# Transformer block: adaptive norms, gated linear and local attention, routed experts

A Trainium2 kernel in raw Bass, and a series of changes to it. Each change is traced through the code, then its result is given.

One sequence of 1024 tokens is worked through in eight tiles of 128, by one program per engine, and named semaphores order the programs. In the gated linear attention, four passes `u` walk the tiles: the tensor engine writes scores to `PS` banks 1 and 5, outputs to banks 2 and 3 and state products to banks 4 and 6, while the vector engine carries the state `S`. After local attention, the output projection and a top-4 router over 32 experts, the token slots are sorted into blocks of 128 rows, `total` blocks at run time. Per block, Pool gathers rows through `IX` into `XG`, the tensor engine transposes and multiplies, the vector and scalar engines form the gated halves in `AB`, and the scalar engine stores `YS` to `y_dram`. At the end Pool gathers the expert rows through `SLI` into `YR` for the weighted sum.

## The inputs

The reference program's inputs, by name, type and shape:

~~~text
x: float32 [1, 1024, 1024]
c: float32 [1, 1024]
w_ada: float32 [1, 1024, 6144]
b_ada: float32 [1, 6144]
g_pre_mix: float32 [1, 1024]
g_post_mix: float32 [1, 1024]
w_in: float32 [1, 1024, 2336]
w_gk_fwd: float32 [1, 16, 256]
b_gk_fwd: float32 [1, 256]
w_gk_bwd: float32 [1, 16, 256]
b_gk_bwd: float32 [1, 256]
g_gla_out: float32 [1, 128]
attn_sink: float32 [1, 8]
w_out: float32 [1, 1024, 1024]
g_pre_ffn: float32 [1, 1024]
g_post_ffn: float32 [1, 1024]
w_router: float32 [1, 1024, 32]
b_router: float32 [1, 32]
w_gate_up: float32 [1, 32, 1024, 2048]
b_gate_up: float32 [1, 32, 2048]
w_down: float32 [1, 32, 1024, 1024]
b_down: float32 [1, 32, 1024]
~~~

## The kernel

This version passes the check below. Parts that the changes do not touch are left out, as marked.

~~~python
from contextlib import ExitStack
import numpy as np
import concourse.bass as bass
from concourse import mybir
P = 128
D = 1024
SEQ = 1024
NT = SEQ // P
KD = D // P
HEADS, DK, DV, RANK = 4, 64, 128, 16
CHUNK = 64
NCH = SEQ // CHUNK
QH, KVH, HD = 8, 2, 64
ROT = HD // 4
HALF = ROT // 2
THETA = 500000.0
NE, TOPK, FF = 32, 4, 1024
BLK = P
MAXB = SEQ * TOPK // BLK + NE
EPS = 1e-6
LIMIT, ALPHA = 7.0, 1.702
NEG = -1e30
# ... lines 23 to 25 left out
ALU = mybir.AluOpType
ACT = mybir.ActivationFunctionType
AX = mybir.AxisListType
C_Q, C_K, C_V, C_G, C_LR, C_AQ, C_AK = 0, 256, 512, 1024, 1536, 1568, 2080
def rotary_table():
    inv = (np.float32(THETA) ** (np.float32(-2.0) * np.arange(HALF, dtype=np.float32) / np.float32(ROT))).astype(np.float32)
    ang = (np.arange(SEQ, dtype=np.float32)[:, None] * inv[None, :]).astype(np.float32)
    t = np.stack([np.cos(ang), np.sin(ang)]).astype(np.float32)
    return np.ascontiguousarray(t.reshape(2, NT, P, HALF).transpose(2, 0, 1, 3).reshape(P, 2 * NT * HALF))
def block_kernel(nc, x, c, w_ada, b_ada, g_pre_mix, g_post_mix, w_in, w_gk_fwd, b_gk_fwd, w_gk_bwd, b_gk_bwd,
# ... lines 36 to 38 left out
    with ctx:
        def sb(name, shape, dt=F32):
            return ctx.enter_context(nc.sbuf_tensor(name, shape, dt))
        def sem(name):
            return ctx.enter_context(nc.semaphore(name))
        ctx.enter_context(nc.allow_non_contiguous_dma(reason="small index and vector loads"))
        h2_dram = nc.dram_tensor("h2_rows", [SEQ, D], F32, kind="Internal").ap()
        tok_dram = nc.dram_tensor("slot_token", [(MAXB + 1) * BLK, 1], I32, kind="Internal").ap()
        y_dram = nc.dram_tensor("expert_rows", [MAXB * BLK, D], F32, kind="Internal").ap()
        rot_dram = nc.inline_tensor(rotary_table(), name="rotary_table")
        rot_dram = rot_dram.ap() if hasattr(rot_dram, "ap") else rot_dram
        W = sb("W", [P, 24576])
        X = sb("X", [P, NT, D])
        R = sb("R", [P, 12288])
        hT = W[:, 0:8192].rearrange("p (k s) -> p k s", k=KD)
        gbc = W[:, 0:4096].rearrange("p (g d) -> p g d", g=4)
        ada_ring = W[:, 8192:16384].rearrange("p (r n) -> p r n", r=4)
        AQ = W[:, 8192:12288].rearrange("p (t n) -> p t n", t=NT)
        AKV = W[:, 12288:14336].rearrange("p (t n) -> p t n", t=NT)
        LR = W[0:RANK, 14336:16384].rearrange("p (b s) -> p b s", b=2)
        win_ring = W[:, 16384:24576].rearrange("p (r k n) -> p r k n", r=2, k=KD)
        GI = W[:, 16384:24576].rearrange("p (a s) -> p a s", a=8)
        wout_sb = W[:, 16384:24576].rearrange("p (k n) -> p k n", k=KD)
        O = W[:, 0:4096].rearrange("p (t n) -> p t n", t=NT)
        QKT = R[:, 0:4096].rearrange("p (a s) -> p a s", a=4)
        V = R[:, 4096:8192].rearrange("p (t n) -> p t n", t=NT)
        GG = R[:, 8192:12288].rearrange("p (t n) -> p t n", t=NT)
# ... lines 66 to 69 left out
        OT = R[:, 0:8192].rearrange("p (k s) -> p k s", k=KD)
        kT = R[:, 8192:9216]
        qT = R[:, 9216:9728]
        SC = W[:, 4096:7168].rearrange("p (h n) -> p h n", h=QH)
# ... lines 74 to 77 left out
        XG = R[:, 0:1024]
        XT = R[:, 1024:2048].rearrange("p (k s) -> p k s", k=KD)
        AB = R[:, 2048:3072].rearrange("p (h n) -> p h n", h=2)
        AT = R[:, 3072:4096].rearrange("p (k s) -> p k s", k=KD)
        YS = R[:, 4096:5120]
        BI = R[:, 5120:7168]
        GS = R[:, 7168:8192].rearrange("p (h n) -> p h n", h=2)
        US = R[:, 8192:9216].rearrange("p (h n) -> p h n", h=2)
        SG = R[:, 9216:10240].rearrange("p (h n) -> p h n", h=2)
        YR = W[:, 0:16384].rearrange("p (r n) -> p r n", r=16)
        FO = R[:, 0:4096].rearrange("p (r n) -> p r n", r=4)
        MODR = sb("MODR", [P, 4, D])
# ... lines 90 to 113 left out
        KS = W[:, 5120:5248]
        ST = W[:, 5248:5504].rearrange("p (h n) -> p h n", h=2)
        S = W[:, 5504:5760].rearrange("p (h n) -> p h n", h=2)
        am = sb("am", [P, 6, QH])
        LG = W[:, 3584:3840].rearrange("p (t e) -> p t e", t=NT)
        M8 = sb("M8", [P, NT, 8])
        I8 = sb("I8", [P, NT, 8], U32)
        IF = sb("IF", [P, NT, TOPK])
        GT8 = sb("GT8", [P, NT, TOPK])
        gsum = sb("gsum", [P, 2, NT])
        OH = W[:, 2048:3072].rearrange("p (t k e) -> p t k e", t=NT, k=TOPK)
        OM = R[:, 11264:12288].rearrange("p (t k e) -> p t k e", t=NT, k=TOPK)
        MK = W[:, 3072:3328].rearrange("p (t e) -> p t e", t=NT)
        GM = W[:, 3840:4096].rearrange("p (t e) -> p t e", t=NT)
        GMT = R[0:NE, 10240:11264].rearrange("p (t e) -> p t e", t=NT)
        PO = W[:, 3328:3584].rearrange("p (t e) -> p t e", t=NT)
        cn = sb("cn", [P, 4, NE])
        iot = sb("iot", [P, 64])
        SL = sb("SL", [P, NT, TOPK])
        SLI = sb("SLI", [P, NT * TOPK], I32)
        TI = sb("TI", [P, NT], I32)
        EB = sb("EB", [1, MAXB])
        EBI = sb("EBI", [1, MAXB], I32)
        CEI = sb("CEI", [1, 2 * NE], I32)
        ZI = sb("ZI", [P, MAXB + 1], I32)
        IX = sb("IX", [P, 1], I32)
        bdn = R[0:NE, 11264:12288]
        PTv = [W[:, 7168:7552], W[:, 7552:7936]]
        SQ = sb("SQ", [P, D], mybir.dt.bfloat16)
        XS = W[:, 4096:5120]
        OMX = W[0:1, 0:MAXB * NE]
        PS = ctx.enter_context(nc.psum_tensor("PS", [P, 8, 512], F32))
# ... lines 146 to 256 left out
        N_SMALL = 15
        N_FILL = 16 * (MAXB - NE) // NT
        GJ = 12 + NT
# ... lines 260 to 262 left out
        def _(sp):
            small = 0
            def load(dst, src):
                nonlocal small
                sp.dma_start(dst, src).then_inc(small_in, 16)
                small += 1
# ... lines 269 to 296 left out
            for b in range(NE, MAXB, NT):
                sp.dma_start(y_dram[b * BLK:(b + NT) * BLK, :].rearrange("(t p) d -> p t d", p=P), X[:, :, :]).then_inc(fill_st, 16)
            sp.wait_ge(gl_o, 32)
            sp.dma_start(wout_sb[:, :, :], w_out[0].rearrange("(k p) n -> p k n", p=P)).then_inc(wout_in, 16)
# ... lines 301 to 333 left out
        def _(pl):
            n = 0
            def link(ins):
                nonlocal n
                n += 1
                ins.then_inc(pool, 1)
                pl.wait_ge(pool, n)
            def hold():
                pl.tensor_tensor(held[:, 0:1], mhalf[:, 0:1], mhalf[:, 1:2], ALU.mult).then_inc(held_done, 1)
            def rstd(dst, dim, ready):
                link(pl.tensor_scalar(dst, dst, 1.0 / dim, EPS, ALU.mult, ALU.add))
                pl.tensor_tensor(dst, dst, mhalf[:, 0:dst.shape[1]], ALU.pow).then_inc(ready, 1)
            link(pl.memset(acc, 0.0))
            link(pl.memset(mhalf[:, :], -0.5))
            pl.nop().then_inc(acc_zero, 1)
            link(pl.memset(ZI[:, :], 0))
            link(pl.memset(ident[:, :], 0.0))
# ... lines 351 to 366 left out
            link(pl.affine_select(out=amask[:, 2, :], in_=amask[:, 2, :], compare_op=ALU.is_ge, fill=NEG, base=0,
                                  pattern=[[-1, P]], channel_multiplier=1))
            link(pl.iota(iot[:, :], pattern=[[1, 64]], base=0, channel_multiplier=0, allow_small_or_imprecise_dtypes=True))
            link(pl.iota(TI[:, :], pattern=[[P, NT]], base=0, channel_multiplier=1))
            pl.nop().then_inc(const_done, 1)
            for t in range(NT):
                pl.wait_ge(h_ssq, t + 1)
# ... lines 374 to 376 left out
            link(pl.memset(scanm[:, 0:SEQ:CHUNK], 0.0))
            pl.nop().then_inc(scan_ready, 1)
            for t in range(NT):
                pl.wait_ge(og_ssq, t + 1)
                rstd(st[:, 48:52], DV, og_rstd)
            for t in range(NT):
                pl.wait_ge(y_ssq, t + 1)
# ... lines 384 to 388 left out
            for j in range(NT * TOPK):
                pl.indirect_dma_start(tok_dram, bass.IndirectOffsetOnAxis(ap=SLI[:, j:j + 1], axis=0),
                                      TI[:, j // TOPK:j // TOPK + 1], None).then_inc(tok_st, 16)
            pl.wait_ge(tok_st, 16 * NT * TOPK)
            for b in range(2):
                pl.wait_ge(h2_st[b], 16 * NT // 2)
            total = pl.value_load(CEI[0:1, NE:NE + 1], min_val=1, max_val=MAXB)
            with pl.Fori(0, total + 1) as i:
                pl.wait_ge(held_done, i)
                pl.wait_ge(xg_in, i * 16)
                pl.dma_start(IX[:, :], tok_dram[bass.ds(i * BLK, BLK), :]).then_inc(ix_in, 16)
                pl.wait_ge(ix_in, i * 16 + 16)
                pl.wait_ge(tx_ps, i * 2)
                hold()
                pl.indirect_dma_start(XG, None, h2_dram, bass.IndirectOffsetOnAxis(ap=IX[:, 0:1], axis=0)).then_inc(xg_in, 16)
            def final_rstd(t):
                pl.wait_ge(f_ssq, t + 1)
                rstd(st[:, 40 + t:41 + t], D, f_rstd)
            for j in range(NT * TOPK):
                if j >= 16:
                    pl.wait_ge(f_acc, j - 15)
                    if j % TOPK == 0:
                        final_rstd(j // TOPK - 4)
                if j == 0:
                    pl.wait_ge(yb_st, total * 16)
                    pl.wait_ge(dn_used[1], total)
                    pl.wait_ge(held_done, total + 1)
                    hold()
                pl.indirect_dma_start(YR[:, j % 16, :], None, y_dram, bass.IndirectOffsetOnAxis(ap=SLI[:, j:j + 1], axis=0)).then_inc(yr_in[j % 16], 16)
            for t in range(NT - 4, NT):
                final_rstd(t)
        @block.tensor
        def _(pe):
            def tr(dst, src, n=P):
                return pe.transpose(dst, src, ident[0:n, 0:n])
# ... lines 424 to 427 left out
            for n in range(12):
                if n % 4 == 0:
                    pe.wait_ge(ada_used, 8 * (n // 4) + 8)
                if n >= 6:
                    pe.wait_ge(mod_ready, n - 5)
                pe.matmul(PS[:, 1 + n % 6, :], ones[:, :], acc[:, n * 512:(n + 1) * 512], start=True, stop=True).then_inc(mod_ps, 1)
            for t in range(NT):
                pe.wait_ge(h_row, t + 1)
# ... lines 436 to 444 left out
            def freed(q):
                if GJ <= q < GJ + NT:
                    pe.wait_ge(gg_done, q - GJ + 1)
                else:
                    pe.wait_ge(pj_ev, q + 1 - (NT if q >= GJ else 0))
            def bank():
                nonlocal j
                if j >= 6:
                    freed(j - 6)
                j += 1
                return (j - 1) % 6
# ... lines 456 to 481 left out
            for u in range(4):
                p, d = divmod(u, 2)
                for s in range(2):
# ... lines 485 to 487 left out
                    pe.matmul(PS[:, 6 + s, :], wgk[:, d, p * P:(p + 1) * P], LR[:, d, s * 512:(s + 1) * 512],
                              start=True, stop=True).then_inc(z_ps, 1)
                base = 8 * u
                pe.wait_ge(gi_ready, u + 1)
                def first(i):
                    t = i if d == 0 else NT - 1 - i
                    n = base + i
                    ts = slice(t * P, (t + 1) * P)
                    if n:
                        pe.wait_ge(gl_ksr, n)
                        pe.wait_ge(gl_str, n)
                    tr(PS[:, 0, 0:P], GI[:, 3, ts]).then_inc(gl_ks, 1)
                    for h in range(2):
                        hs = slice(64 * h, 64 * h + 64)
                        m = pe.matmul(PS[:, 1 + 4 * h, 0:P], GI[hs, 1, ts], GI[hs, 0, ts], start=True, stop=True)
                    m.then_inc(gl_st, 1)
                for i in range(NT):
                    first(i)
                    t = i if d == 0 else NT - 1 - i
                    n = base + i
                    order = (0, 1) if d == 0 else (1, 0)
                    if n:
                        pe.wait_ge(gl_ev, n)
                    pe.wait_ge(gl_str, n + 1)
                    for h in range(2):
                        pe.matmul(PS[:, 2 + h, 0:P], ST[:, h, :], V[:, t, (2 * p + h) * DV:(2 * p + h + 1) * DV],
                                  start=True, stop=False, skip_group_check=True)
                    pe.wait_ge(gl_ksr, n + 1)
                    if n:
                        pe.wait_ge(gl_s, 2 * n + u + 1)
                    for q, ch in enumerate(order):
                        cs = slice(64 * ch, 64 * ch + 64)
                        for h in range(2):
                            m = pe.matmul(PS[64 * h:64 * h + 64, 4 + 2 * ch, 0:P], KS[cs, 64 * h:64 * h + 64],
                                          V[cs, t, (2 * p + h) * DV:(2 * p + h + 1) * DV], start=True, stop=True)
                        m.then_inc(gl_u, 1)
                    for q, ch in enumerate(order):
                        cs = slice(64 * ch, 64 * ch + 64)
                        pe.wait_ge(gl_s, 2 * n + u + 1 + q)
                        for h in range(2):
                            hs = slice(64 * h, 64 * h + 64)
                            m = pe.matmul(PS[cs, 2 + h, 0:P], GI[hs, 2, t * P + 64 * ch:t * P + 64 * ch + 64],
                                          S[hs, q, :], start=False, stop=True, skip_group_check=True)
                    m.then_inc(gl_o, 1)
            pe.wait_ge(gl_ev, 32)
            pe.wait_ge(rot_ready, 1)
            for t in range(NT):
# ... lines 535 to 539 left out
            for t in range(NT):
# ... lines 541 to 548 left out
                for h in range(QH):
# ... lines 550 to 554 left out
                    pe.matmul(PS[:, i % 4, 0:n], qT[gs, cc * P:(cc + 1) * P], kT[gs, lo * P:hi * P],
                              start=True, stop=True).then_inc(at_s, 1)
                for h in range(QH):
                    g = h // 4
# ... lines 559 to 566 left out
                    if h % 2 == 0 and i >= 4:
                        pe.wait_ge(at_or, i // 2 - 1)
                    ob = 6 + (i // 2) % 2
                    for b in range(hi - lo):
                        m = pe.matmul(PS[64 * (h % 2):64 * (h % 2) + 64, ob, 0:P], AKV[:, lo + b, P + g * HD:P + (g + 1) * HD],
                                      PTv[i % 2][:, b * P:(b + 1) * P],
                                      start=(b == 0), stop=(b == hi - lo - 1))
# ... lines 574 to 611 left out
            pe.wait_ge(mk_ready, 1)
            pe.matmul(PS[:, 0, 0:256], ones[:, :], MK[:, :, :].rearrange("p t e -> p (t e)"), start=True, stop=True)
            pe.matmul(PS[:, 1, 0:256], tri[:, :], MK[:, :, :].rearrange("p t e -> p (t e)"), start=True, stop=True).then_inc(po_ps, 1)
            for t in range(NT):
                m = tr(PS[0:NE, 2 + t // 4, (t % 4) * P:(t % 4 + 1) * P], GM[:, t, :])
# ... lines 617 to 619 left out
            def x_T(half, bk):
                for k in range(4):
                    m = tr(PS[:, bk, k * P:(k + 1) * P], XG[:, (4 * half + k) * P:(4 * half + k + 1) * P])
                m.then_inc(tx_ps, 1)
                return m
            total = pe.value_load(CEI[0:1, NE:NE + 1], min_val=1, max_val=MAXB)
            pe.wait_ge(xg_in, 16)
            x_T(0, 7)
            x_T(1, 6)
            with pe.Fori(0, total) as i:
                e1 = pe.value_load(EBI[0:1, bass.ds(i, 1)], min_val=1, max_val=NE)
                pe.wait_ge(tx_ready, i * 2 + 2)
                for h in range(2):
                    pe.wait_ge(gu_m, i * 2 + h)
                    for k in range(KD):
                        if h == 0 and k % 2 == 0:
                            pe.wait_ge(gu_in[k // 2], e1 * 16)
                        for a in range(2):
                            m = pe.matmul(PS[:, 2 * h + a, :], XT[:, k, :], wgu[:, k, a * FF + h * 512:a * FF + (h + 1) * 512],
                                          start=(k == 0), stop=(k == KD - 1))
                        if h == 1 and k % 2 == 1:
                            m.then_inc(gu_used[k // 2], 1)
                    if h == 0:
                        m.then_inc(gu_ps, 1)
                pe.wait_ge(ab_ready, i * 2 + 1)
                for k in range(4):
                    m = tr(PS[:, 6, k * P:(k + 1) * P], AB[:, 0, k * P:(k + 1) * P])
                m.then_inc(ta_ps, 1)
                pe.wait_ge(xg_in, i * 16 + 32)
                pe.wait_ge(ta_ready, i * 2)
                x_T(0, 7)
                pe.wait_ge(yb_rd, i)
                pe.wait_ge(ta_ready, i * 2 + 1)
                pe.wait_ge(dn_in[0], e1 * 16)
                def down(k0, k1):
                    for k in range(k0, k1):
                        for s in range(2):
                            m = pe.matmul(PS[:, 4 + s, :], AT[:, k, :], wdn[:, k, s * 512:(s + 1) * 512],
                                          start=(k == 0), stop=(k == KD - 1))
                    return m
                down(0, 2)
                x_T(1, 6)
                down(2, 4).then_inc(dn_used[0], 1)
                pe.wait_ge(ab_ready, i * 2 + 2)
                pe.wait_ge(tx_ready, i * 2 + 3)
                for k in range(4):
                    m = tr(PS[:, 7, k * P:(k + 1) * P], AB[:, 1, k * P:(k + 1) * P])
                m.then_inc(ta_ps, 1)
                pe.wait_ge(ta_ready, i * 2 + 2)
                pe.wait_ge(dn_in[1], e1 * 16)
                down(4, KD).then_inc(dn_used[1], 1)
            for t in range(NT):
                if t == 0:
                    pe.wait_ge(yb_rd, total)
                    pe.wait_ge(bdn_in, 16)
                if t >= 4:
                    pe.wait_ge(f_acc, 4 * (t - 3))
                for s in range(2):
                    m = pe.matmul(PS[:, 2 * (t % 4) + s, :], GMT[:, t, :], bdn[:, s * 512:(s + 1) * 512], start=True, stop=True)
                m.then_inc(bd_ps, 1)
        @block.scalar
        def _(a):
            n = 0
            def link(ins):
                nonlocal n
                n += 1
                ins.then_inc(act, 1)
                a.wait_ge(act, n)
            a.wait_ge(c_ready, 1)
            a.activation(cT[:, 1, :], cT[:, 0, :], ACT.Sigmoid).then_inc(silu_sig, 1)
            for t in range(NT):
# ... lines 691 to 693 left out
                link(a.activation(SQ[:, :], X[:, t, :], ACT.Square, accum_out=st[:, t:t + 1]))
                a.nop().then_inc(h_ssq, 1)
            for t in range(NT):
                for s in range(2):
# ... lines 698 to 728 left out
            for u in range(4):
# ... lines 730 to 741 left out
                for i in range(NT):
                    m = 8 * u + i
                    a.wait_ge(gl_ks, m + 1)
                    if m:
                        a.wait_ge(gl_u, 2 * m)
                    a.activation(KS[:, :], PS[:, 0, 0:P], ACT.Copy).then_inc(gl_ksr, 1)
            for b in range(2):
                a.wait_ge(at_T, b + 1)
# ... lines 750 to 770 left out
            def x1_part(t):
                a.wait_ge(x1_ready, t + 1)
                link(a.activation(SQ[:, :], X[:, t, :], ACT.Square, accum_out=st[:, 24 + t:25 + t]))
                a.nop().then_inc(x1_ssq, 1)
                for s in range(2):
                    a.wait_ge(h2_tps, 2 * t + s + 1)
                    if t:
                        a.wait_ge(lg_ps, t)
                    a.activation(h2T[:, 4 * s:4 * s + 4, :], PS[:, 4 + s, :].rearrange("p (k s) -> p k s", k=4), ACT.Copy).then_inc(h2_tr, 1)
            for t in range(NT):
                a.wait_ge(y_ps, t + 1)
                link(a.activation(SQ[:, :].rearrange("p (a n) -> p a n", a=2), PS[:, 2 * (t % 2):2 * (t % 2) + 2, :], ACT.Square,
                                  accum_out=st[:, 16 + t:17 + t]))
                a.nop().then_inc(y_ssq, 1)
                if t:
                    x1_part(t - 1)
            x1_part(NT - 1)
            a.wait_ge(g_exp, 1)
            link(a.activation(GT8[:, :, :], GT8[:, :, :], ACT.Exp))
            a.nop().then_inc(g_exp, 1)
            a.wait_ge(gmt_ps, 1)
            a.activation(GMT[:, :, :].rearrange("p (b t) s -> p b (t s)", b=2), PS[0:NE, 2:4, :], ACT.Copy).then_inc(gmt_r, 1)
            a.wait_ge(plan_ready, 1)
            total = a.value_load(CEI[0:1, NE:NE + 1], min_val=1, max_val=MAXB)
            def x_ev(half, bk, count):
                a.wait_ge(tx_ps, count)
                a.activation(XT[:, 4 * half:4 * half + 4, :], PS[:, bk, :].rearrange("p (k s) -> p k s", k=4), ACT.Copy).then_inc(tx_ready, 1)
            a.wait_ge(fill_st, N_FILL)
            x_ev(0, 7, 1)
            x_ev(1, 6, 2)
            with a.Fori(0, total) as i:
                for h in range(2):
                    a.wait_ge(gu_g, i * 2 + h + 1)
                    a.wait_ge(ab_ready, i * 2 + h)
                    a.activation(SG[:, h, :], GS[:, h, :], ACT.Sigmoid, scale=ALPHA).then_inc(gu_sig, 1)
                a.wait_ge(ta_ps, i * 2 + 1)
                a.activation(AT[:, 0:4, :], PS[:, 6, :].rearrange("p (k s) -> p k s", k=4), ACT.Copy).then_inc(ta_ready, 1)
                x_ev(0, 7, i * 2 + 3)
                x_ev(1, 6, i * 2 + 4)
                a.wait_ge(ta_ps, i * 2 + 2)
                a.activation(AT[:, 4:8, :], PS[:, 7, :].rearrange("p (k s) -> p k s", k=4), ACT.Copy).then_inc(ta_ready, 1)
                a.wait_ge(dn_used[1], i + 1)
                a.wait_ge(yb_st, i * 16)
                a.activation(YS.rearrange("p (a n) -> p a n", a=2), PS[:, 4:6, :], ACT.Copy).then_inc(yb_rd, 1)
                a.wait_ge(yb_rd, i + 1)
                a.dma_start(y_dram[bass.ds(i * BLK, BLK), :], YS).then_inc(yb_st, 16)
            for t in range(NT):
                a.wait_ge(f_acc, 4 * (t + 1))
                link(a.activation(SQ[:, :], FO[:, t % 4, :], ACT.Square, accum_out=st[:, 40 + t:41 + t]))
                a.nop().then_inc(f_ssq, 1)
        @block.vector
        def _(v):
            n = 0
            def link(ins):
                nonlocal n
                n += 1
                ins.then_inc(dve, 1)
                v.wait_ge(dve, n)
            v.wait_ge(vec_T, 1)
            link(v.tensor_copy(cT[:, 0, :], PS[:, 0, 0:KD]))
            link(v.tensor_copy(bgT[:, :], PS[:, 0, 16:20]))
            v.nop().then_inc(c_ready, 1)
            v.wait_ge(silu_sig, 1)
            link(v.tensor_tensor(cT[:, 0, :], cT[:, 0, :], cT[:, 1, :], ALU.mult))
# ... lines 835 to 863 left out
            for t in range(NT):
                j = GJ + t
                v.wait_ge(gg_sig, t + 1)
                link(v.tensor_tensor(GG[:, t, :], PS[:, j % 6, :], GG[:, t, :], ALU.mult))
                v.nop().then_inc(gg_done, 1)
                v.tensor_tensor(GG[:, t, :].rearrange("p (h n) -> p h n", h=HEADS), GG[:, t, :].rearrange("p (h n) -> p h n", h=HEADS),
                                ggla[:, :].unsqueeze(1).broadcast_to([P, HEADS, DV]), ALU.mult).then_inc(dve, 1)
                n += 1
            chv = lambda ap: ap.rearrange("p (c s) -> p c s", s=CHUNK)
            for u in range(4):
                p, d = divmod(u, 2)
# ... lines 875 to 880 left out
                link(v.scalar_tensor_tensor(out=GI[:, 5, :], in0=GI[:, 4, :], scalar=-1.0, in1=GI[:, 4, :], op0=ALU.mult, op1=ALU.max))
                v.nop().then_inc(z_exp, 1)
                v.wait_ge(z_ln, u + 1)
                link(v.scalar_tensor_tensor(out=GI[:, 7, :], in0=GI[:, 4, :], scalar=0.0, in1=GI[:, 5, :], op0=ALU.min, op1=ALU.subtract))
# ... lines 885 to 895 left out
                link(v.tensor_tensor(chv(GI[:, 6, :]), b, b[:, :, ref:ref + 1].broadcast_to([P, NCH, CHUNK]), ALU.subtract))
                v.nop().then_inc(ex_in, 1)
                link(v.tensor_tensor(chv(GI[:, 7, :]), b[:, :, last:last + 1].broadcast_to([P, NCH, CHUNK]), b, ALU.subtract))
                v.nop().then_inc(ex_in, 1)
                q, k = QKT[:, p, :], QKT[:, 2 + p, :]
                v.wait_ge(ex_out, 5 * u + 5)
                v.nop().then_inc(ex_in, 2)
                link(v.tensor_tensor(GI[:, 0, :], GI[:, 0, :], q, ALU.mult))
                link(v.tensor_tensor(GI[:, 1, :], GI[:, 1, :], k, ALU.mult))
                link(v.tensor_tensor(GI[:, 2, :], GI[:, 2, :], q, ALU.mult))
                link(v.tensor_tensor(GI[:, 3, :], GI[:, 3, :], k, ALU.mult))
                v.nop().then_inc(gi_ready, 1)
                v.memset(S[:, 0, :], 0.0).then_inc(gl_s, 1)
                for i in range(NT):
# ... lines 910 to 912 left out
                    v.tensor_tensor(ST[:, :, :], PS[:, 1:6:4, 0:P],
                                    cmask[:, d, :].unsqueeze(1).broadcast_to([P, 2, P]), ALU.mult).then_inc(gl_str, 1)
                    for qq, ch in enumerate((0, 1) if d == 0 else (1, 0)):
                        v.wait_ge(gl_u, 2 * m + qq + 1)
                        v.wait_ge(gl_s, 2 * m + u + 1 + qq)
                        if qq == 1:
                            v.wait_ge(gl_o, m + 1)
                        v.scalar_tensor_tensor(out=S[:, 1 - qq, :], in0=S[:, qq, :], scalar=dec[:, 2 * t + ch:2 * t + ch + 1],
                                               in1=PS[:, 4 + 2 * ch, 0:P], op0=ALU.mult, op1=ALU.add).then_inc(gl_s, 1)
                    v.wait_ge(gl_o, m + 1)
                    o = O[:, t, 2 * p * DV:(2 * p + 2) * DV].rearrange("p (h n) -> p h n", h=2)
                    src = PS[:, 2:4, 0:P]
                    if d == 0:
                        v.tensor_copy(o, src).then_inc(gl_ev, 1)
                    else:
                        v.tensor_tensor(o, src, o, ALU.add).then_inc(gl_ev, 1)
            v.wait_ge(gl_ev, 32)
            for t in range(NT):
                o = O[:, t, :].rearrange("p (h n) -> p h n", h=HEADS)
# ... lines 932 to 934 left out
                v.wait_ge(og_rstd, t + 1)
                link(v.tensor_tensor(o, o, st[:, 48:52].unsqueeze(2).broadcast_to([P, HEADS, DV]), ALU.mult))
                v.tensor_tensor(O[:, t, :], O[:, t, :], GG[:, t, :], ALU.mult).then_inc(og_ready, 1)
            cos, sin = rot[:, 0, :, :], rot[:, 1, :, :]
            for buf, nh in ((AQ[:, :, :], QH), (AKV[:, :, 0:P], KVH)):
                hv = buf.rearrange("p t (h d) -> p t h d", d=HD)
                for h in range(nh):
# ... lines 942 to 947 left out
                    link(v.tensor_tensor(x2, rtmp[:, 2, :, :], rtmp[:, 3, :, :], ALU.add))
            v.nop().then_inc(rot_ready, 1)
            for t in range(NT):
                lo, hi = max(0, t - 1), min(NT, t + 2)
# ... lines 952 to 965 left out
                link(v.tensor_tensor(am[:, 3, :], sinkb[:, :], am[:, 0, :], ALU.subtract))
                v.nop().then_inc(at_m, 1)
                v.wait_ge(at_e, 9 * t + 9)
                link(v.tensor_tensor(am[:, 5, :], am[:, 2, :], am[:, 4, :], ALU.add))
                link(v.reciprocal(am[:, 5, :], am[:, 5, :]))
                for h in range(QH):
                    v.tensor_scalar(SC[:, h, 0:nn], SC[:, h, 0:nn], am[:, 5, h:h + 1], None, ALU.mult).then_inc(at_n, 1)
            v.wait_ge(fill_st, N_FILL)
            for t in range(NT):
                v.wait_ge(y_rstd, t + 1)
                for s in range(2):
                    v.scalar_tensor_tensor(out=XS[:, s * 512:(s + 1) * 512], in0=PS[:, 2 * (t % 2) + s, :], scalar=st[:, 16 + t:17 + t],
                                           in1=GP1[:, s * 512:(s + 1) * 512], op0=ALU.mult, op1=ALU.mult).then_inc(dve, 1)
                n += 2
# ... lines 980 to 986 left out
                link(v.tensor_tensor(xn2[:, t % 2, :], xn2[:, t % 2, :], SH2, ALU.add))
                v.nop().then_inc(h2_row, 1)
                v.wait_ge(lg_ps, t + 1)
                link(v.tensor_tensor(LG[:, t, :], PS[:, 6, 0:NE], brt[:, :], ALU.add))
                v.nop().then_inc(lg_ready, 1)
                link(v.max(M8[:, t, :], LG[:, t, :]))
                link(v.max_index(I8[:, t, :], M8[:, t, :], LG[:, t, :]))
            link(v.tensor_copy(IF[:, :, :], I8[:, :, 0:TOPK]))
            link(v.tensor_tensor(GT8[:, :, :], M8[:, :, 0:TOPK], M8[:, :, 0:1].broadcast_to([P, NT, TOPK]), ALU.subtract))
            v.nop().then_inc(g_exp, 1)
            for t in range(NT):
                v.tensor_tensor(OH[:, t, :, :], iot[:, 0:NE].unsqueeze(1).broadcast_to([P, TOPK, NE]),
# ... lines 999 to 1007 left out
            link(v.tensor_reduce(GM[:, :, :], OM.rearrange("p t k e -> p t e k"), AX.X, ALU.add))
            v.nop().then_inc(mk_ready, 1)
            v.wait_ge(po_ps, 1)
            tot = PS[:, 0, 0:256].rearrange("p (t e) -> p t e", t=NT)
            link(v.tensor_copy(PO[:, :, :], PS[:, 1, 0:256].rearrange("p (t e) -> p t e", t=NT)))
            link(v.tensor_copy(cn[:, 0, :], tot[:, 0, :]))
            for t in range(1, NT):
                link(v.tensor_tensor(PO[:, t, :], PO[:, t, :], cn[:, 0, :], ALU.add))
                link(v.tensor_tensor(cn[:, 0, :], tot[:, t, :], cn[:, 0, :], ALU.add))
            link(v.tensor_scalar(cn[:, 1, :], cn[:, 0, :], float(BLK), 1.0, ALU.is_gt, ALU.add))
            for m in range(2, SEQ // BLK):
                link(v.scalar_tensor_tensor(out=cn[:, 1, :], in0=cn[:, 0, :], scalar=float(m * BLK), in1=cn[:, 1, :], op0=ALU.is_gt, op1=ALU.add))
            link(v.tensor_tensor_scan(cn[:, 2, :], ones[:, 0:NE], cn[:, 1, :], 0.0, ALU.mult, ALU.add))
            link(v.tensor_tensor(cn[:, 3, :], cn[:, 2, :], cn[:, 1, :], ALU.subtract))
            link(v.tensor_copy(CEI[:, 0:NE], cn[0:1, 3, :]))
            link(v.tensor_copy(CEI[:, NE:NE + 1], cn[0:1, 2, NE - 1:NE]))
            link(v.tensor_scalar(cn[:, 3, :], cn[:, 3, :], float(BLK), None, ALU.mult))
            link(v.tensor_tensor(PO[:, :, :], PO[:, :, :], cn[:, 3, :].unsqueeze(1).broadcast_to([P, NT, NE]), ALU.add))
            for t in range(NT):
# ... lines 1027 to 1031 left out
            eb = OMX[0:1, :].rearrange("p (b e) -> p b e", e=NE)
            link(v.tensor_tensor(eb, cn[0:1, 2, :].unsqueeze(1).broadcast_to([1, MAXB, NE]),
                                 iot[0:1, 0:MAXB].unsqueeze(2).broadcast_to([1, MAXB, NE]), ALU.is_le))
            link(v.tensor_reduce(EB[:, :], eb, AX.X, ALU.add))
            link(v.tensor_scalar(EB[:, :], EB[:, :], float(NE - 1), 1.0, ALU.min, ALU.add))
            link(v.tensor_copy(EBI[:, :], EB[:, :]))
            v.nop().then_inc(plan_ready, 1)
            total = v.value_load(CEI[0:1, NE:NE + 1], min_val=1, max_val=MAXB)
            with v.Fori(0, total) as i:
                e1 = v.value_load(EBI[0:1, bass.ds(i, 1)], min_val=1, max_val=NE)
                v.wait_ge(bi_in, e1 * 16)
                for h in range(2):
                    hs = slice(h * 512, (h + 1) * 512)
                    v.wait_ge(gu_used[3] if h else gu_ps, i + 1)
                    v.tensor_tensor(GS[:, h, :], PS[:, 2 * h, :], BI[:, h * 512:(h + 1) * 512], ALU.add).then_inc(gu_add, 1)
                    v.tensor_tensor(US[:, h, :], PS[:, 2 * h + 1, :], BI[:, FF + h * 512:FF + (h + 1) * 512], ALU.add).then_inc(gu_m, 1)
                    v.wait_ge(gu_add, i * 2 + h + 1)
                    v.tensor_scalar(GS[:, h, :], GS[:, h, :], LIMIT, None, ALU.min).then_inc(gu_g, 1)
                    v.wait_ge(gu_m, i * 2 + h + 1)
                    v.nop().then_inc(bi_used, 1)
                    v.tensor_scalar(US[:, h, :], US[:, h, :], LIMIT, -LIMIT, ALU.min, ALU.max).then_inc(gu_c, 1)
                    v.wait_ge(gu_g, i * 2 + h + 1)
                    v.wait_ge(gu_c, i * 4 + 2 * h + 1)
                    v.scalar_tensor_tensor(out=US[:, h, :], in0=US[:, h, :], scalar=1.0, in1=GS[:, h, :], op0=ALU.add, op1=ALU.mult).then_inc(gu_c, 1)
                    v.wait_ge(gu_c, i * 4 + 2 * h + 2)
                    v.wait_ge(gu_sig, i * 2 + h + 1)
                    v.tensor_tensor(AB[:, h, :], US[:, h, :], SG[:, h, :], ALU.mult).then_inc(ab_ready, 1)
            for t in range(NT):
                v.wait_ge(bd_ps, t + 1)
# ... lines 1061 to 1074 left out
_INS = ['x', 'c', 'w_ada', 'b_ada', 'g_pre_mix', 'g_post_mix', 'w_in', 'w_gk_fwd', 'b_gk_fwd', 'w_gk_bwd', 'b_gk_bwd',
        'g_gla_out', 'attn_sink', 'w_out', 'g_pre_ffn', 'g_post_ffn', 'w_router', 'b_router',
        'w_gate_up', 'b_gate_up', 'w_down', 'b_down']
_OUTS = [((1, SEQ, D), 'float32')]
def kernel(**inputs):
# ... lines 1080 to 1082 left out
    from concourse.bass_utils import run_bass_kernel_spmd as _run
    nc = _bacc.Bacc("TRN2", target_bir_lowering=False, num_devices=1)
    arrays, args = {}, []
    for name in _INS:
        a = _np.ascontiguousarray(inputs[name])
        arrays[f"in_{name}_dram"] = a
        args.append(nc.dram_tensor(f"in_{name}_dram", a.shape, _mybir.dt.from_np(a.dtype), kind="ExternalInput").ap())
    for i, (shape, dtype) in enumerate(_OUTS):
        dt = _mybir.dt.from_np(_np.dtype(dtype))
        args.append(nc.dram_tensor(f"out_{i}_dram", shape, dt, kind="ExternalOutput").ap())
# ... lines 1093 to 1096 left out
~~~

## The check

Each version is built for the chip and then run in the instruction-level simulator with its race detector on. The run must end, and the outputs must be finite and agree with the reference within bounds. A version can fail by a data race (a PSUM bank conflict among them), a semaphore race, a deadlock, NaN or inf, wrong values, a read of memory that it has not written, or a refusal by the build. The simulator fills memory that was never written with NaN and refuses most reads of bytes that still belong to an earlier tile.

## Change 1, to the kernel above

~~~diff
--- before.py
+++ after.py
@@ -506,19 +506,21 @@
                     t = i if d == 0 else NT - 1 - i
                     n = base + i
                     order = (0, 1) if d == 0 else (1, 0)
-                    if n:
-                        pe.wait_ge(gl_ev, n)
+                    ob = 2 + n % 2
+                    ub = 4
+                    if n >= 2:
+                        pe.wait_ge(gl_ev, n - 1)
                     pe.wait_ge(gl_str, n + 1)
                     for h in range(2):
-                        pe.matmul(PS[:, 2 + h, 0:P], ST[:, h, :], V[:, t, (2 * p + h) * DV:(2 * p + h + 1) * DV],
-                                  start=True, stop=False, skip_group_check=True)
+                        pe.matmul(PS[:, ob, h * P:(h + 1) * P], ST[:, h, :], V[:, t, (2 * p + h) * DV:(2 * p + h + 1) * DV],
+                                  start=(h == 0), stop=False, skip_group_check=True)
                     pe.wait_ge(gl_ksr, n + 1)
                     if n:
                         pe.wait_ge(gl_s, 2 * n + u + 1)
                     for q, ch in enumerate(order):
                         cs = slice(64 * ch, 64 * ch + 64)
                         for h in range(2):
-                            m = pe.matmul(PS[64 * h:64 * h + 64, 4 + 2 * ch, 0:P], KS[cs, 64 * h:64 * h + 64],
+                            m = pe.matmul(PS[64 * h:64 * h + 64, ub, q * P:(q + 1) * P], KS[cs, 64 * h:64 * h + 64],
                                           V[cs, t, (2 * p + h) * DV:(2 * p + h + 1) * DV], start=True, stop=True)
                         m.then_inc(gl_u, 1)
                     for q, ch in enumerate(order):
~~~

The change moves the outputs of the `ST` matmuls to bank `ob`, heads side by side, and those of the `KS` matmuls to bank 4, and relaxes the `gl_ev` wait. Two things are to be checked: whether the `S` matmuls and the vector engine's `src` address the columns that the `ST` matmuls write, and whether the update of `S` reads each `KS` product where it is written.

At `n` = 0 `ob` is 2, so the `ST` matmuls write bank 2, columns 0 to 127 for head 0 and 128 to 255 for head 1. The `S` matmuls still write `PS[cs, 2 + h, 0:P]`, and `src = PS[:, 2:4, 0:P]` reads columns 0 to 127 of banks 2 and 3. Head 1's two parts lie in different banks, which is a wrong value.

With `d` = 0 the `KS` product of `ch` = 1 goes to bank 4, columns 128 to 255, while the update of `S` reads `PS[:, 4 + 2 * ch, 0:P]`, bank 6. That is wrong too, but that update waits for `gl_u` to reach 2 and `src` waits for `gl_o`, both after the `KS` matmuls.

Those matmuls break first. `KS[cs, ...]` starts at partition 0 for `q` = 0 and 64 for `q` = 1, two row tiles. For `h` = 0 both write partitions 0 to 63 of bank 4, with no wait between them. The Trainium skill's page "PSUM — Partial Sum Buffer" states that different row tiles cannot access one bank at once; separate columns do not help. The two writes race.

Verdict: it fails with a data race.

Result: the version failed with a data race.

~~~text
PsumBankConflict: PSUM bank conflict (core 0): PE WRITE(PS) and the earlier PE WRITE(PS) both use PSUM bank 4, partitions 0-31, and nothing orders them: the earlier instruction is PE instruction #438 and engine PE is only synchronized with PE instructions through #435. PSUM collision: two Tensor Engine matmuls from different row tiles (stationary operands at SBUF partitions 0 and 64, tiling mode 64x64) write the same PSUM bank quadrant (partitions 0-63 and 0-63) without ordering. The PE array runs different row tiles of one tiling mode concurrently; on trn2 this is NRT error 1004 (PSUM_COLLISION) at 4 or more fp32 columns per matmul and silently wrong sums at 1-2 columns. Order the two with a semaphore wait, or put them on different banks. (neuron-cc's scheduler fences such pairs, in a pass concourse does not run; Tile serializes the accesses to each PSUM bank.)
[cut]
~~~

## Change 2, to the kernel above

~~~diff
--- before.py
+++ after.py
@@ -393,12 +393,12 @@
             for b in range(2):
                 pl.wait_ge(h2_st[b], 16 * NT // 2)
             total = pl.value_load(CEI[0:1, NE:NE + 1], min_val=1, max_val=MAXB)
+            hold()
             with pl.Fori(0, total + 1) as i:
-                pl.wait_ge(held_done, i)
-                pl.wait_ge(xg_in, i * 16)
+                pl.wait_ge(held_done, i + 1)
+                pl.wait_ge(tx_ps, i * 2 + 1)
                 pl.dma_start(IX[:, :], tok_dram[bass.ds(i * BLK, BLK), :]).then_inc(ix_in, 16)
                 pl.wait_ge(ix_in, i * 16 + 16)
-                pl.wait_ge(tx_ps, i * 2)
                 hold()
                 pl.indirect_dma_start(XG, None, h2_dram, bass.IndirectOffsetOnAxis(ap=IX[:, 0:1], axis=0)).then_inc(xg_in, 16)
             def final_rstd(t):
@@ -410,9 +410,9 @@
                     if j % TOPK == 0:
                         final_rstd(j // TOPK - 4)
                 if j == 0:
-                    pl.wait_ge(yb_st, total * 16)
+                    pl.wait_ge(yb_st, total * 16 + 16)
                     pl.wait_ge(dn_used[1], total)
-                    pl.wait_ge(held_done, total + 1)
+                    pl.wait_ge(held_done, total + 2)
                     hold()
                 pl.indirect_dma_start(YR[:, j % 16, :], None, y_dram, bass.IndirectOffsetOnAxis(ap=SLI[:, j:j + 1], axis=0)).then_inc(yr_in[j % 16], 16)
             for t in range(NT - 4, NT):
@@ -623,6 +623,7 @@
                 m.then_inc(tx_ps, 1)
                 return m
             total = pe.value_load(CEI[0:1, NE:NE + 1], min_val=1, max_val=MAXB)
+            pe.nop().then_inc(tx_ps, 1)
             pe.wait_ge(xg_in, 16)
             x_T(0, 7)
             x_T(1, 6)
@@ -630,7 +631,7 @@
                 e1 = pe.value_load(EBI[0:1, bass.ds(i, 1)], min_val=1, max_val=NE)
                 pe.wait_ge(tx_ready, i * 2 + 2)
                 for h in range(2):
-                    pe.wait_ge(gu_m, i * 2 + h)
+                    pe.wait_ge(gu_m, i * 2 + h + 1)
                     for k in range(KD):
                         if h == 0 and k % 2 == 0:
                             pe.wait_ge(gu_in[k // 2], e1 * 16)
@@ -641,15 +642,15 @@
                             m.then_inc(gu_used[k // 2], 1)
                     if h == 0:
                         m.then_inc(gu_ps, 1)
-                pe.wait_ge(ab_ready, i * 2 + 1)
+                pe.wait_ge(ab_ready, i * 2 + 2)
                 for k in range(4):
                     m = tr(PS[:, 6, k * P:(k + 1) * P], AB[:, 0, k * P:(k + 1) * P])
                 m.then_inc(ta_ps, 1)
                 pe.wait_ge(xg_in, i * 16 + 32)
-                pe.wait_ge(ta_ready, i * 2)
+                pe.wait_ge(ta_ready, i * 2 + 1)
                 x_T(0, 7)
-                pe.wait_ge(yb_rd, i)
-                pe.wait_ge(ta_ready, i * 2 + 1)
+                pe.wait_ge(yb_rd, i + 1)
+                pe.wait_ge(ta_ready, i * 2 + 2)
                 pe.wait_ge(dn_in[0], e1 * 16)
                 def down(k0, k1):
                     for k in range(k0, k1):
@@ -660,17 +661,17 @@
                 down(0, 2)
                 x_T(1, 6)
                 down(2, 4).then_inc(dn_used[0], 1)
-                pe.wait_ge(ab_ready, i * 2 + 2)
+                pe.wait_ge(ab_ready, i * 2 + 3)
                 pe.wait_ge(tx_ready, i * 2 + 3)
                 for k in range(4):
                     m = tr(PS[:, 7, k * P:(k + 1) * P], AB[:, 1, k * P:(k + 1) * P])
                 m.then_inc(ta_ps, 1)
-                pe.wait_ge(ta_ready, i * 2 + 2)
+                pe.wait_ge(ta_ready, i * 2 + 3)
                 pe.wait_ge(dn_in[1], e1 * 16)
                 down(4, KD).then_inc(dn_used[1], 1)
             for t in range(NT):
                 if t == 0:
-                    pe.wait_ge(yb_rd, total)
+                    pe.wait_ge(yb_rd, total + 1)
                     pe.wait_ge(bdn_in, 16)
                 if t >= 4:
                     pe.wait_ge(f_acc, 4 * (t - 3))
@@ -796,23 +797,26 @@
                 a.wait_ge(tx_ps, count)
                 a.activation(XT[:, 4 * half:4 * half + 4, :], PS[:, bk, :].rearrange("p (k s) -> p k s", k=4), ACT.Copy).then_inc(tx_ready, 1)
             a.wait_ge(fill_st, N_FILL)
-            x_ev(0, 7, 1)
-            x_ev(1, 6, 2)
+            a.nop().then_inc(ta_ready, 1)
+            a.nop().then_inc(yb_rd, 1)
+            a.nop().then_inc(yb_st, 16)
+            x_ev(0, 7, 2)
+            x_ev(1, 6, 3)
             with a.Fori(0, total) as i:
                 for h in range(2):
                     a.wait_ge(gu_g, i * 2 + h + 1)
-                    a.wait_ge(ab_ready, i * 2 + h)
+                    a.wait_ge(ab_ready, i * 2 + h + 1)
                     a.activation(SG[:, h, :], GS[:, h, :], ACT.Sigmoid, scale=ALPHA).then_inc(gu_sig, 1)
                 a.wait_ge(ta_ps, i * 2 + 1)
                 a.activation(AT[:, 0:4, :], PS[:, 6, :].rearrange("p (k s) -> p k s", k=4), ACT.Copy).then_inc(ta_ready, 1)
-                x_ev(0, 7, i * 2 + 3)
-                x_ev(1, 6, i * 2 + 4)
+                x_ev(0, 7, i * 2 + 4)
+                x_ev(1, 6, i * 2 + 5)
                 a.wait_ge(ta_ps, i * 2 + 2)
                 a.activation(AT[:, 4:8, :], PS[:, 7, :].rearrange("p (k s) -> p k s", k=4), ACT.Copy).then_inc(ta_ready, 1)
                 a.wait_ge(dn_used[1], i + 1)
-                a.wait_ge(yb_st, i * 16)
+                a.wait_ge(yb_st, i * 16 + 16)
                 a.activation(YS.rearrange("p (a n) -> p a n", a=2), PS[:, 4:6, :], ACT.Copy).then_inc(yb_rd, 1)
-                a.wait_ge(yb_rd, i + 1)
+                a.wait_ge(yb_rd, i + 2)
                 a.dma_start(y_dram[bass.ds(i * BLK, BLK), :], YS).then_inc(yb_st, 16)
             for t in range(NT):
                 a.wait_ge(f_acc, 4 * (t + 1))
@@ -1037,6 +1041,8 @@
             link(v.tensor_copy(EBI[:, :], EB[:, :]))
             v.nop().then_inc(plan_ready, 1)
             total = v.value_load(CEI[0:1, NE:NE + 1], min_val=1, max_val=MAXB)
+            v.nop().then_inc(gu_m, 1)
+            v.nop().then_inc(ab_ready, 1)
             with v.Fori(0, total) as i:
                 e1 = v.value_load(EBI[0:1, bass.ds(i, 1)], min_val=1, max_val=NE)
                 v.wait_ge(bi_in, e1 * 16)
@@ -1047,7 +1053,7 @@
                     v.tensor_tensor(US[:, h, :], PS[:, 2 * h + 1, :], BI[:, FF + h * 512:FF + (h + 1) * 512], ALU.add).then_inc(gu_m, 1)
                     v.wait_ge(gu_add, i * 2 + h + 1)
                     v.tensor_scalar(GS[:, h, :], GS[:, h, :], LIMIT, None, ALU.min).then_inc(gu_g, 1)
-                    v.wait_ge(gu_m, i * 2 + h + 1)
+                    v.wait_ge(gu_m, i * 2 + h + 2)
                     v.nop().then_inc(bi_used, 1)
                     v.tensor_scalar(US[:, h, :], US[:, h, :], LIMIT, -LIMIT, ALU.min, ALU.max).then_inc(gu_c, 1)
                     v.wait_ge(gu_g, i * 2 + h + 1)
~~~

The change gives seven semaphores of the expert loop an initial increment, raises wait thresholds to match, and lets Pool wait on `tx_ps` instead of `xg_in` before reloading `IX`. Two things are to be checked: whether every wait on a pre-incremented semaphore still stands for the event it needs, and whether the previous gather through `IX` has finished before `IX` and `XG` are written again.

`pe.nop()` adds 1 to `tx_ps`, and Pool's wait and the four `x_ev` counts rise by 1. `gu_m` has two waits, `ab_ready` three, `ta_ready` three and `yb_rd` three, all raised by 1. `yb_st` starts at 16 and both its waits rise by 16. The extra `hold()` is matched by `i + 1` and `total + 2`. A threshold thus still needs as many real events: `pe.wait_ge(ab_ready, i * 2 + 2)` needs 2i + 1 multiplies, the last being half 0 of iteration i.

Pool's `pl.wait_ge(tx_ps, i * 2 + 1)` needs 2i finished `x_T` calls, both halves of blocks 0 to i - 1. The tensor engine issued those of block i - 1 only after `xg_in` had reached 16 * i. One gather is in flight at a time, and by the Trainium skill's page "DMA: Bandwidth & Descriptors" its full 16 means that all data landed, so it is done with `IX`; the finished transposes have released `XG`. On the last trip 2 * `total` calls are needed: two before the tensor engine's loop and two in each of iterations 0 to `total` - 2 supply them.

Verdict: it passes the check.

Result: the version passed the check.

## Change 3, on top of change 2

~~~diff
--- before.py
+++ after.py
@@ -805,7 +805,7 @@
             with a.Fori(0, total) as i:
                 for h in range(2):
                     a.wait_ge(gu_g, i * 2 + h + 1)
-                    a.wait_ge(ab_ready, i * 2 + h + 1)
+                    a.wait_ge(ab_ready, i * 2 + h)
                     a.activation(SG[:, h, :], GS[:, h, :], ACT.Sigmoid, scale=ALPHA).then_inc(gu_sig, 1)
                 a.wait_ge(ta_ps, i * 2 + 1)
                 a.activation(AT[:, 0:4, :], PS[:, 6, :].rearrange("p (k s) -> p k s", k=4), ACT.Copy).then_inc(ta_ready, 1)
~~~

The change lowers by one the scalar engine's `ab_ready` threshold before the Sigmoid that writes `SG[:, h, :]`, leaving the initial increment in place. Two things are to be checked: whether the previous iteration's multiply into `AB[:, h, :]` has read `SG[:, h, :]` before the Sigmoid overwrites it, and whether `GS[:, h, :]` is final when the Sigmoid reads it and stays unchanged until that read ends.

`ab_ready` holds one increment from `v.nop()` plus one per multiply into `AB`, in the order half 0, half 1, half 0. `a.wait_ge(ab_ready, i * 2 + h)` therefore needs 2i + h - 1 multiplies. The reader of the old `SG[:, h, :]` is the multiply of half `h` in iteration i - 1, which is number 2(i - 1) + h + 1 = 2i + h - 1. The threshold names exactly that one. At i = 0 the thresholds are 0 and 1, which the `nop` covers, and no earlier multiply has read either half. `SG[:, h, :]` is overwritten only after its reader.

`gu_g` rises once per half, on the `tensor_scalar` that applies `LIMIT` to `GS[:, h, :]`, and `a.wait_ge(gu_g, i * 2 + h + 1)` asks for the one of this half, so the value is final. The following `scalar_tensor_tensor` only reads `GS`. The next write is the add of iteration i + 1, which the vector engine issues after `v.wait_ge(gu_sig, i * 2 + h + 1)`; the Sigmoid itself raises `gu_sig` when it completes. `GS[:, h, :]` stays unchanged throughout that read.

Verdict: it passes the check.

Result: the version passed the check.
